# A change to a kernel

A Trainium2 kernel in raw Bass. Each change is traced through the code before it is run; then its result is given, and at the end why.

## The inputs

From the reference program:

~~~python
D_MODEL = 1024
BATCH = 1
SEQ = 512
DEPTH = 1
DEC_BATCH = 8
DEC_SEQ = 1
PAST_LEN = 256
PAGE_SIZE = 128
SSD_EXPAND = 2
D_INNER = SSD_EXPAND * D_MODEL
SSD_HEAD_DIM = 64
SSD_HEADS = D_INNER // SSD_HEAD_DIM
SSD_GROUPS = 4
SSD_HPG = SSD_HEADS // SSD_GROUPS
SSD_STATE = 128
SSD_CONV = 4
SSD_CONV_DIM = D_INNER + 2 * SSD_GROUPS * SSD_STATE
SSD_CHUNK = 128
NSA_HEADS = 16
NSA_KV_HEADS = 4
NSA_GQ = NSA_HEADS // NSA_KV_HEADS
NSA_HEAD_DIM = 64
CMP_LEN = 32
CMP_STRIDE = 16
CMP_RATIO = CMP_LEN // CMP_STRIDE
CMP_HIDDEN = 2 * NSA_HEAD_DIM
SEL_BLOCK = 64
SEL_TOPN = 16
SEL_FORCE = 1.0e4
WINDOW = 512
QUERY_BLOCK = 128
MEM_TOKENS = 256
MEM_HEADS = 4
MEM_HEAD_DIM = 256
D_FF = 2816
FFN_CONV = 3
ROPE_THETA = 10000.0
EPS = 1e-6
N_BRANCH = 3
IN_SIZES = (D_INNER, SSD_CONV_DIM, SSD_HEADS, NSA_HEADS * NSA_HEAD_DIM,
            6 * NSA_KV_HEADS * NSA_HEAD_DIM, 3 * NSA_HEADS, MEM_HEADS * MEM_HEAD_DIM,
            N_BRANCH * D_MODEL)
D_IN_PROJ = sum(IN_SIZES)
~~~

The reference program's inputs, by name, type and shape:

~~~text
x_prompt: float32 [1, 512, 1024]
x_sample: float32 [8, 1, 1024]
cache_nsa_cmp_k: float32 [1, 20, 128, 4, 64]
cache_nsa_cmp_v: float32 [1, 20, 128, 4, 64]
cache_nsa_sel_k: float32 [1, 20, 128, 4, 64]
cache_nsa_sel_v: float32 [1, 20, 128, 4, 64]
state_nsa_win_k: float32 [1, 8, 256, 4, 64]
state_nsa_win_v: float32 [1, 8, 256, 4, 64]
state_ssd_conv: float32 [1, 8, 3, 3072]
state_ssd: float32 [1, 8, 32, 64, 128]
cache_mem_k: float32 [1, 8, 256, 4, 256]
cache_mem_v: float32 [1, 8, 256, 4, 256]
state_ffn_conv: float32 [1, 8, 2, 5632]
page_table: int32 [8, 2]
mem_prompt: float32 [1, 256, 1024]
norm_mix: float32 [1, 1024]
w_in: float32 [1, 1024, 11856]
b_merge: float32 [1, 3, 1024]
ssd_conv_w: float32 [1, 4, 3072]
ssd_conv_b: float32 [1, 3072]
ssd_dt_bias: float32 [1, 32]
ssd_a_log: float32 [1, 32]
ssd_d: float32 [1, 32]
ssd_norm: float32 [1, 2048]
w_ssd_o: float32 [1, 2048, 1024]
nsa_q_norm: float32 [1, 64]
nsa_k_norm: float32 [1, 3, 64]
cmp_k_pe: float32 [1, 32, 64]
cmp_k_w1: float32 [1, 2048, 128]
cmp_k_w2: float32 [1, 128, 64]
cmp_v_pe: float32 [1, 32, 64]
cmp_v_w1: float32 [1, 2048, 128]
cmp_v_w2: float32 [1, 128, 64]
w_nsa_o: float32 [1, 1024, 1024]
mem_norm: float32 [1, 1024]
w_mem_kv: float32 [1, 1024, 2048]
mem_q_norm: float32 [1, 256]
mem_k_norm: float32 [1, 256]
w_mem_o: float32 [1, 1024, 1024]
w_out: float32 [1, 1024, 1024]
norm_ffn: float32 [1, 1024]
w_up: float32 [1, 1024, 5632]
ffn_conv_w: float32 [1, 3, 5632]
ffn_conv_b: float32 [1, 5632]
w_down: float32 [1, 2816, 1024]
~~~

## The kernel

This version passes the check below. Parts that the changes do not touch are left out, as marked.

~~~python
from contextlib import ExitStack
import numpy as np
import concourse.bass as bass
from concourse import mybir
F32 = mybir.dt.float32
F32R = mybir.dt.float32r
BF16 = mybir.dt.bfloat16
I32 = mybir.dt.int32
ACT = mybir.ActivationFunctionType
ALU = mybir.AluOpType
AX_X = mybir.AxisListType.X
P = 128
D_MODEL = 1024
SEQ = 512
DEC = 8
COLS = SEQ + DEC
PAST = 256
PAGE = 128
PAGES = PAST // PAGE
KC = D_MODEL // P
TT = SEQ // P
D_INNER = 2048
DI = D_INNER // P
SSD_HEADS = 32
GROUPS = 4
HPG = SSD_HEADS // GROUPS
HEAD_P = 64
STATE = 128
CONV = 4
XBC = (D_INNER + 2 * GROUPS * STATE) // P
HEADS = 16
KV = 4
GQ = HEADS // KV
HD = 64
CMP_LEN = 32
CMP_STRIDE = 16
NCP = SEQ // CMP_STRIDE - 1
NCS = PAST // CMP_STRIDE - 1
MEM = 256
# ... lines 40 to 48 left out
SAMPLE = slice(SEQ, COLS)
class Order:
    def __init__(self, eng, sem):
        self.eng, self.sem, self.base, self.n = eng, sem, 0, 0
# ... lines 53 to 55 left out
    def settle(self):
        self.eng.wait_ge(self.sem, self.base + self.n)
    def enter(self, i, per, first=0):
        self.start, self.per = self.base + self.n - first * per, per
# ... lines 60 to 63 left out
class Stage:
# ... lines 65 to 67 left out
    def sb(self, name, shape, dt=F32):
        return self.ctx.enter_context(self.nc.sbuf_tensor(name, shape, dt))
    def here(self):
        return -(-self.nc.sbuf_base // 32) * 32
    def over(self, name, shape, dt, offset):
        return self.nc.alloc_sbuf_tensor_at(name, shape, dt, offset=offset)
    def ps(self, name, shape):
        return self.ctx.enter_context(self.nc.psum_tensor(name, shape, F32))
    def sem(self, name):
        sem = self.nc.alloc_semaphore(name)
        Stage.taken.append(sem)
        return sem
    @staticmethod
    def hold(semaphores):
        for sem in semaphores:
# ... lines 83 to 96 left out
class SplitWeights:
    def __init__(self, s, name, w_dram, raw=None, rings_of=None):
        self.w, self.kin, self.tiles = w_dram, w_dram.shape[2], w_dram.shape[0]
        self.per = -(-self.kin // KC)
# ... lines 101 to 106 left out
        self.landed = [s.sem(f"{name}_landed{u}") for u in range(2)]
# ... lines 108 to 157 left out
    def write_high(self, act, i, b):
        q = i * (2 * self.per) + b
        act.wait_ge(self.landed[b % 2], 16 * (i * self.per + (b // 2 + 1)))
        if isinstance(q, int) and q < 2:
            act.copy(self.ring[:, b % 2, 0], self.raw[:, b % 2]).then_inc(self.high, 1)
            return
        act.wait_ge(self.used, q - 1)
        act.copy(self.ring[:, b % 2, 0], self.raw[:, b % 2]).then_inc(self.high, 1)
# ... lines 166 to 239 left out
def norm_columns(nc, name, src, src_dram, dst, gain, ones, eps, chunks, parts, width, following):
    with ExitStack() as ctx:
# ... lines 242 to 248 left out
        landed = s.sem(name + "_landed")
# ... lines 250 to 302 left out
def project_ssd(nc, d, c, tiles_of_c, h, zt, zt_at, xbct, xbct_at, tails, conv_s, dt_raw, gates_raw, w, results, scratch, seg, rows_landed, masked):
# ... lines 304 to 309 left out
    with ExitStack() as ctx:
# ... lines 311 to 334 left out
        dve_order, stored, silu_done = s.sem("ssd_dve"), s.sem("ssd_stored"), s.sem("ssd_silu_done")
# ... lines 336 to 490 left out
        def _(dve):
            o = Order(dve, dve_order)
            dve.memset(pad[:, :, 0:CONV - 1], 0.0).then_inc(evacuated, 2)
            def split_chunk(k):
                dve.wait_ge(high, k + 1)
                dve.tensor_tensor(h[:, 1, k, :], n2[:, k % 2, :], h[:, 0, k, :].bitcast(F32), ALU.subtract).then_inc(
                    low, 1)
            dve.wait_ge(first_landed, 16)
            for k in range(KC):
                dve.wait_ge(plain_high, k + 1)
                dve.scalar_tensor_tensor(out=plain[:, 1, k, :], in0=x[:, k, :], scalar=c["norm_mix"][:, k:k + 1],
                                         in1=plain[:, 0, k, :].bitcast(F32), op0=ALU.mult, op1=ALU.subtract).then_inc(
                    plain_low, 1)
                if k:
# ... lines 505 to 507 left out
                    dve.tensor_tensor(sq_sum, sq_sum, sq[:, k % 2, :], ALU.add).then_inc(gathered, 1)
            def plain_tile(t):
                w.finished(dve, t // 2, t % 2)
                dve.tensor_tensor(halves(zt[:, t, :]), pp[:, t % 2, :, 0:HALF], halves(r[:]), ALU.mult).then_inc(evacuated, 1)
            dve.wait_ge(scaled, 1)
            dve.wait_ge(lone_used, 1)
            rows = slice(GATE_ROW, GATE_ROW + 3 * HEADS)
# ... lines 515 to 535 left out
            def convolve(t, b, q):
# ... lines 537 to 550 left out
                dve.tensor_copy(at(tails, t), pad[:, b, SEQ:SEQ + CONV - 1]).then_inc(convolved, 1)
# ... lines 552 to 562 left out
GATE_ROW = 64
class StepSizes:
    def __init__(self, s, d, c, dt_raw, ec, wend, cdec, log_dt_cum, dtr, dxs, scratch, pct, pex):
        H = SSD_HEADS
        self.d, self.c, self.dt_raw, self.dxs = d, c, dt_raw, dxs
        self.ec, self.wend, self.cdec, self.log_dt_cum, self.dtr = ec, wend, cdec, log_dt_cum, dtr
# ... lines 569 to 571 left out
        self.both = s.sb("dt_both", [H, 2, DEC])
# ... lines 573 to 585 left out
    def dve_all(self, dve):
        H = SSD_HEADS
        c, dt_raw, dxs, both, dtar, dts, dta = self.c, self.dt_raw, self.dxs, self.both, self.dtar, self.dts, self.dta
        t, ab, e, sq, p, a, cum, dend = (self.t, self.ab, self.e, self.sq, self.p, self.a, self.cum, self.dend)
        wend, log_dt_cum, dtr, cumt = self.wend, self.log_dt_cum, self.dtr, self.cumt
# ... lines 591 to 613 left out
        dve.tensor_copy(both[:, 0, :], dts[:, SAMPLE]).then_inc(ready, 1)
# ... lines 615 to 630 left out
    def act_b(self, act):
        act.wait_ge(self.dve_order, 2)
        act.activation(self.e[:], self.ab[:], ACT.Exp, scale=-1.0).then_inc(self.act_order, 1)
    def act_c(self, act):
        act.wait_ge(self.ready, 1)
        act.activation(self.both[:, 1, :], self.dta[:, SAMPLE], ACT.Exp).then_inc(self.act_order, 1)
    def act_d(self, act):
# ... lines 638 to 641 left out
        act.activation(self.log_dt_cum[:], self.log_dt_cum[:], ACT.Ln).then_inc(self.exped, 1)
        act.dma_start(self.d["cum_rows"].rearrange("k (h i) -> h k i", h=SSD_HEADS),
                      self.cumt[:].rearrange("h (k i) -> h k i", k=TT)).then_inc(self.rows_stored, 16)
    def pe_rows(self, pe):
        H = SSD_HEADS
        pe.wait_ge(self.ready, 1)
        for n, src in enumerate((self.dts, self.dta)):
            for k in range(TT):
                mm = pe.transpose(self.ptr[:, n, k, :], src[:, k * P:(k + 1) * P], self.c["ident"][0:H, 0:H])
        mm.then_inc(self.pe_order, 1)
    def pe_sums(self, pe):
        tri, ones = self.c["tri"], self.c["ones"]
        pe.wait_ge(self.ready, 2)
        rows = self.dtar[:]
        pe.matmul(self.psum[:, 0], tri[:], rows, start=True, stop=True)
        pe.matmul(self.psum[:, 1], ones[:], rows, start=True, stop=True)
        for k in range(TT):
            mm = pe.matmul(self.pct[0:SSD_HEADS, k * P:(k + 1) * P], self.dtar[:, k], tri[:],
                           start=True, stop=True)
        mm.then_inc(self.pe_order, 1)
        pe.wait_ge(self.act_order, 3)
        pe.wait_ge(self.expand_landed, 16)
        for k in range(DI):
# ... lines 665 to 690 stand in the diff
            "p (u k n) -> p u k n", u=TT, k=HC)
        pcb = s.ps("sc_pcb", [P, 4, P])
        px = s.ps("sc_px", [P, HPG, HEAD_P])
        pyd = s.ps("sc_pyd", [P, HPG, HEAD_P])
        pyo = s.ps("sc_pyo", [P, HPG, HEAD_P])
# ... lines 696 to 710 stand in the diff
        def slot_of(v):
            return (v + AHEAD // 2) % AHEAD
        def where(v):
            g, k = divmod(v, TT)
            return g, k, slice(k * P, (k + 1) * P)
        def of_state(name, v):
            g, k, _ = where(v)
            h0 = (k % 2) * HC
            return d[name][g * 2 + k // 2, :, h0:h0 + HC, :]
        @block.sync
        def _(sp):
            def load_rows(v):
                g, k, _ = where(v)
                sp.dma_start(seg[:, slot_of(v)].rearrange("p a b -> p (a b)"),
                             d["cum_rows"][k:k + 1, g * HPG * P:(g + 1) * HPG * P].broadcast_to([P, HPG * P])).then_inc(rows_landed[v % AHEAD], 16)
            for v in range(TT):
                if v >= FIRST_ROWS:
                    load_rows(v)
                sp.dma_start(ring[:, v], of_state("ssd_state", v)).then_inc(landed[v], 16)
            for v in range(STEPS):
# ... lines 731 to 742 stand in the diff
            sp.wait_ge(state_done, STEPS)
            sp.dma_start(d["out_p_ssd"], state[:]).then_inc(prompt_stored, 16)
            for k in range(TT):
                sp.wait_ge(stored[k], 16 * GROUPS)
            sp.wait_ge(prompt_stored, 16)
        @block.gpsimd
        def _(pool):
            def hide_future(v):
# ... lines 751 to 764 stand in the diff
                zk = zt[:, g * XC:(g + 1) * XC, pos]
                pool.tensor_tensor(zk, zk, yx[:, v % 2], ALU.mult).then_inc(gated, 1)
            def scale(v):
                g, k, _ = where(v)
                pool.wait_ge(carried, v + 1)
                if k:
                    pool.wait_ge(state_done, v)
                    st = state[:, g].rearrange("p (a b) -> p a b", a=HPG)
                    pool.tensor_tensor(st, st, cdec[:, k, g * HPG:(g + 1) * HPG].unsqueeze(2).broadcast_to(
                        [P, HPG, HEAD_P]), ALU.mult).then_inc(scaled, 1)
            def weigh_first(v):
                g, k, _ = where(v)
# ... lines 777 to 779 left out
                pool.tensor_tensor(xend[:, v % 2, 0:BY_POOL], xt[:, v % 2, 0:BY_POOL],
                                   wend[:, k, g * HPG:g * HPG + BY_POOL].unsqueeze(2).broadcast_to([P, BY_POOL, HEAD_P]),
                                   ALU.mult).then_inc(weighed, 1)
            def mix(v):
                pool.wait_ge(taken, v + 1)
                pool.wait_ge(exped, v + 1)
                if v >= 2:
# ... lines 787 to 796 stand in the diff
                scale(v)
# ... lines 798 to 810 stand in the diff
            def front(v):
                g, k, pos = where(v)
                b, cc = xbct[:, DI + g, pos], xbct[:, DI + GROUPS + g, pos]
                if v:
                    pe.wait_ge(ready, v)
                pe.matmul(pcb[:, 0, :], b, cc, start=True, stop=True)
                pe.transpose(pcb[:, 1, :], b, c["ident"][:])
                for j in range(XC):
# ... lines 819 to 838 stand in the diff
                    front(v + 1)
                if v:
                    turn_y(v - 1)
                    pe.wait_ge(state_done, v)
                pe.wait_ge(ready, v + 1)
                pe.wait_ge(weighed, v + 1)
                mm = pe.matmul(pst[:].rearrange("p a b -> p (a b)"), br[:, v % 2, 1, :],
                               xend[:, v % 2].rearrange("p a b -> p (a b)"), start=True, stop=True)
                if k:
                    mm = pe.matmul(pyo[:].rearrange("p a b -> p (a b)"), xbct[:, DI + GROUPS + g, pos], state[:, g],
# ... lines 849 to 852 left out
                pe.wait_ge(mixed_up, v + 1)
                for e in range(HPG):
                    mm = pe.matmul(pyd[:, e, :], m[:, v % 2, e, :], xt[:, v % 2, e, :], start=True, stop=True)
# ... lines 856 to 860 left out
        def _(act):
            act.preload_act_table(ACT.Exp)
            def times_d(v):
# ... lines 864 to 866 left out
                for j in range(XC):
                    ins = act.activation(yx[:, v % 2, j, :], xbct[:, g * XC + j, pos], ACT.Copy,
                                         scale=c["ssd_d"][:, g * XC + j:g * XC + j + 1])
                ins.then_inc(weighed_d, 1)
            def decays(v):
                g, k, _ = where(v)
                act.wait_ge(masked, v + 1)
                for e in range(HPG):
                    at_e = seg[:, slot_of(v), e, :]
                    ins = act.activation(at_e, at_e, ACT.Exp, bias=log_dt_cum[:, k, g * HPG + e:g * HPG + e + 1])
                ins.then_inc(exped, 1)
            def take_front(v):
                g, k, _ = where(v)
                act.wait_ge(fronted, v + 1)
                if v >= 2:
# ... lines 882 to 912 stand in the diff
            def of_heads(t, v, first=0):
                g, k, _ = where(v)
                return t[:, k, g * HPG + first:(g + 1) * HPG].unsqueeze(2).broadcast_to([P, HPG - first, HEAD_P])
            def weigh(v):
                dve.wait_ge(taken, v + 1)
# ... lines 918 to 939 stand in the diff
                o.settle()
            def add_dx(v):
                dve.wait_ge(turned, v + 1)
                dve.wait_ge(weighed_d, v + 1)
                dve.tensor_tensor(yx[:, v % 2], yx[:, v % 2], pt, ALU.add).then_inc(gained, 1)
            def take_in(v):
                g, k, _ = where(v)
                dve.wait_ge(multiplied, v + 1)
                st = state[:, g].rearrange("p (a b) -> p a b", a=HPG)
                if k:
                    o(dve.tensor_tensor(y[:], pyo[:], of_heads(ec, v), ALU.mult))
                    o.settle()
                    dve.tensor_tensor(y[:], y[:], pyd[:], ALU.add).then_inc(y_done, 1)
                    dve.wait_ge(scaled, g * (TT - 1) + k)
                    dve.tensor_tensor(st, st, pst[:], ALU.add).then_inc(state_done, 1)
                else:
# ... lines 956 to 961 stand in the diff
                if v == 0:
                    weigh(0)
                    step(0)
                    read_state(0)
                    weigh(1)
                else:
                    step(v)
                    add_dx(v - 1)
                    read_state(v)
                    if v + 1 < STEPS:
                        weigh(v + 1)
                take_in(v)
            add_dx(STEPS - 1)
            dve.wait_ge(sample_x, 2)
            dve.tensor_tensor(xd[:], xd[:], y_s[:].rearrange("p s k -> p k s"), ALU.add).then_inc(sample_x, 1)
            dve.wait_ge(sample_x, 3)
            dve.tensor_tensor(zt[:, :, SAMPLE], zt[:, :, SAMPLE], xd[:], ALU.mult)
def merge_ssd(nc, d, c, zt, r, h, mixed, w, following):
# ... lines 980 to 983 left out
    with ExitStack() as ctx:
# ... lines 985 to 989 left out
        po = s.ps("ms_po", [P, 2, 2, 512])
# ... lines 991 to 1008 left out
        def _(pe):
# ... lines 1010 to 1013 left out
            pe.wait_ge(summed, DI)
# ... lines 1015 to 1026 left out
        def _(act):
            act.preload_act_table(ACT.Sigmoid)
            def square(k):
                if k >= 3:
                    act.wait_ge(summed, k - 1)
                act.activation(sq[:, k % 2, :] if k else acc[:], zt[:, k, :], ACT.Square).then_inc(squared, 1)
            def take_high(k):
                act.wait_ge(gained, k + 1)
                act.copy(split[:, 0, k, :], zt[:, k, :]).then_inc(high, 1)
# ... lines 1036 to 1049 left out
            act.activation(r[:], r[:], ACT.Exp, scale=-0.5).then_inc(r_ready, 1)
# ... lines 1051 to 1056 left out
        def _(dve):
            dve.memset(r[0:1, 0:1], 0.0).then_inc(evacuated, 2)
            dve.memset(r[0:1, 1:2], 0.0).then_inc(summed, 1)
            def take_low(k):
                dve.wait_ge(high, k + 1)
                dve.tensor_tensor(split[:, 1, k, :], zt[:, k, :], split[:, 0, k, :].bitcast(F32), ALU.subtract).then_inc(
                    low, 1)
            for k in range(DI):
                dve.wait_ge(squared, k + 1)
                dve.tensor_scalar(zt[:, k, :], zt[:, k, :], c["ssd_norm"][:, k:k + 1], None, ALU.mult).then_inc(gained, 1)
                if k:
                    dve.wait_ge(summed, k)
                    dve.tensor_tensor(acc[:], acc[:], sq[:, k % 2, :], ALU.add).then_inc(summed, 1)
# ... lines 1070 to 1073 left out
            with dve.Fori(0, KC // 2) as i:
                for u in range(2):
# ... lines 1076 to 1080 left out
                    dve.tensor_tensor(halves(m), po[:, u, :, 0:HALF], halves(m), ALU.mult).then_inc(evacuated, 1)
# ... lines 1082 to 1087 left out
class CompressedPages:
    def __init__(self, s, d):
        self.d = d
        self.rows = s.sb("cp_rows", [P, 2, DEC * PAGES, KV, CMP_STRIDE // 2, PAGE // CMP_STRIDE])
        self.table = s.sb("cp_table", [1, DEC * PAGES], I32)
        self.table_landed = s.sem("cp_table_landed")
        self.landed = [s.sem("cp_landed_" + x) for x in "kv"]
    def load_table(self, sp):
        sp.dma_start(self.table[:], self.d["page_table"]).then_inc(self.table_landed, 16)
    def load(self, sp, n):
# ... lines 1098 to 1101 left out
        for kind, pool in enumerate(pools):
            sp.dma_start(self.rows[:, kind, n], pool[bass.ds(page, 1)].rearrange("a p k l n -> (a p) k l n")
                         ).then_inc(self.landed[kind], 16)
def project_nsa(nc, d, c, h, qk, vt, tables, pages, w, end, pos, laid):
    with ExitStack() as ctx:
# ... lines 1107 to 1115 left out
        evacuated, stored, squared, summed, logged, scaled, normed = (s.sem("nq_" + x) for x in (
# ... lines 1117 to 1130 left out
        def _(sp):
# ... lines 1132 to 1146 left out
            sp.dma_start(d["out_k"], qk[:, NQ:NR, :]).then_inc(stored, 16)
# ... lines 1148 to 1220 left out
def compress_rows(nc, d, c, qk, kct, vcp, vcs, vt, gates_raw, vr, gates, gates_s, pages, scratch, rows_stored, pos, laid):
# ... lines 1222 to 1224 left out
    CHUNKS = PAST // CMP_STRIDE
# ... lines 1226 to 1228 left out
    with ExitStack() as ctx:
# ... lines 1230 to 1255 left out
        rows = [(slice(i * P, (i + 1) * P), P) for i in range(TT)] + [(SAMPLE, DEC)]
# ... lines 1257 to 1366 left out
        def _(dve):
# ... lines 1368 to 1376 left out
            def join(kind):
# ... lines 1378 to 1381 left out
                half = CHUNKS // PAGES
# ... lines 1383 to 1403 left out
def attend_prompt(nc, d, c, qk, vr, gates, kct, vcp, ot, kt_sel, vt, v_landed, following):
    PAIRS = KV // 2
    JOBS = [None] + [(i, (b,)) for i in (3, 2) for b in range(2)] + [(i, (0, 1)) for i in (1, 0)]
# ... lines 1407 to 1410 left out
    with ExitStack() as ctx:
# ... lines 1412 to 1415 left out
        pt = s.sb("ap_pt", [P, 2, 2, SEQ])
# ... lines 1417 to 1470 left out
        def _(pool):
            def copy(g, ch):
                pool.tensor_tensor(qs[:, ch, :], at(qk, g + ch * GQ)[:, PROMPT],
                                   c["neg_scale"][:].broadcast_to([P, SEQ]), ALU.mult).then_inc(copied, 1)
            def scale(g, ch, j):
# ... lines 1476 to 1491 left out
            pool.tensor_copy(eye[:], c["ident"][:]).then_inc(walled, 1)
# ... lines 1493 to 1497 left out
        def _(pe):
            ident = c["ident"]
            def score(g, ch, j, first=False):
# ... lines 1501 to 1505 left out
                if j == 0:
                    for i in range(TT):
                        for h in range(2):
                            half, u = slice(h * HD, (h + 1) * HD), 2 * ch + h
                            mm = pe.matmul(psS[:, slot(ch, j), h, i * 32:i * 32 + NCP], qs[half, ch, i * P:(i + 1) * P],
                                           kct[half, u * NCP:(u + 1) * NCP], start=True, stop=True)
                else:
# ... lines 1513 to 1517 left out
                    for m, b in enumerate(bs):
                        for h in range(2):
                            half = slice(h * HD, (h + 1) * HD)
# ... lines 1521 to 1587 left out
        def _(dve):
# ... lines 1589 to 1641 left out
            def evacuate(g, ch, j, first=False):
# ... lines 1643 to 1646 left out
                rows, w = (slice(0, NCP), SEQ) if j == 0 else (slice(0, P), len(JOBS[j][1]) * width(j))
# ... lines 1648 to 1683 left out
            per = o.n - before
# ... lines 1685 to 1691 left out
        def _(act):
            act.preload_act_table(ACT.Exp)
            def weights(g, ch, j, first=False):
# ... lines 1695 to 1702 left out
                for m, b in enumerate(bs):
                    for h in range(2):
                        ins = act.activation(pr[:, h, b, OFF[i]:OFF[i + 1]], of_scores(ch, j)[:, h, m, :], ACT.Exp,
                                             scale=-1.0, bias=nb[:, i, h, b:b + 1],
# ... lines 1707 to 1724 left out
MC = D_MODEL // P
MD = D_MODEL // MEM_HEADS
HALVES = MD // P
MEM_SCALE = MD ** -0.5
SLOTS = 4
class Ring:
    def __init__(self, raw, ring):
        self.raw, self.ring = raw, ring
def merge_nsa(nc, d, c, w, qk, vr, gates_s, kct, vcs, ot, split, kt, vt, v_landed, h, mixed, mem, squares, mem_split,
# ... lines 1734 to 1738 left out
    with ExitStack() as ctx:
# ... lines 1740 to 1761 left out
        po = banks[:, 6, 0:KV * HD]
# ... lines 1763 to 1969 left out
        def _(dve):
# ... lines 1971 to 2035 left out
            for ch in range(2):
                for par in range(2):
                    half = slice(par * HD, (par + 1) * HD)
# ... lines 2039 to 2065 left out
        following.begun = True
def project_mem(nc, d, c, h, mem, mk, mvt, mv, qm, w, ring, landed, following, spare):
    KB = MEM // P
    TILES = 3 * MC
    HEADS_K, JOBS = MEM_HEADS, 2 * MEM_HEADS
    FIRST_V = 2 * MC
    with ExitStack() as ctx:
        s = Stage(nc, ctx)
        sq = spare[:, 0:HALVES * COLS].rearrange("p (a n) -> p a n", a=HALVES)
        both = spare[:, HALVES * COLS:(HALVES + 1) * COLS]
# ... lines 2076 to 2081 left out
        rows_done, rows_out, stored = s.sem("mp_rows"), s.sem("mp_rows_out"), s.sem("mp_stored")
# ... lines 2083 to 2123 left out
        def _(pe):
            def rows(t):
# ... lines 2126 to 2150 left out
        def _(act):
            act.preload_act_table_set("natural_log_exp_and_others")
            for q in range(TILES):
# ... lines 2154 to 2163 left out
                if j is not None:
# ... lines 2165 to 2169 left out
                    act.activation(r[:, 0:width].rearrange("p (a n) -> p a n", a=n), pss[:, 0:n, 0:width // n], ACT.Ln,
                                   scale=1.0 / MD, bias=c["eps"][:, 0:1]).then_inc(logged, 1)
# ... lines 2172 to 2207 left out
        following.begun = True
def memory_branch(nc, d, c, h, om, both, mk, mv, qm, mixed, mixed_split, w, ring, landed, following, gate, spare):
    KB = MEM // P
    QUERIES = 2 * P
    JOBS = MEM_HEADS * TT // 2
    BEFORE = KC - 2
    with ExitStack() as ctx:
# ... lines 2215 to 2268 left out
        def _(pe):
            ident = c["ident"]
# ... lines 2271 to 2302 left out
            def sample(n):
                q, rows, dst = n % DEC, qd if n < DEC else wd, sample_scores if n < DEC else sample_values
# ... lines 2305 to 2485 left out
        following.begun = True
def finish_layer(nc, d, c, h, x, split, act_t, w_out, w_up, w_down, spare, end):
    with ExitStack() as ctx:
# ... lines 2489 to 2501 left out
        po, pd, total = pp[:, 0], pp[:, 0], pp[:, 1, 1]
# ... lines 2503 to 2507 left out
        evacuated, convolved, silued, dve_order, state_landed, stored, made, out_high, out_low = (
# ... lines 2509 to 2583 left out
        def _(act):
# ... lines 2585 to 2592 left out
            def take_high(t):
                act.wait_ge(added, t + 1)
                act.activation(h[:, 0, t, :], x[:, t, :], ACT.Copy, scale=c["norm_ffn"][:, t:t + 1]).then_inc(high, 1)
# ... lines 2596 to 2610 left out
            act.activation(r[:], r[:], ACT.Exp, scale=-0.5).then_inc(scaled, 1)
# ... lines 2612 to 2616 left out
            def join(t, u):
                act.wait_ge(made, t + 1)
                act.copy(act_t[:, 0, bass.ds(t, 1), :].rearrange("p a n -> p (a n)"), sil[:, u, :]).then_inc(out_high, 1)
            def first_tap(t, u):
# ... lines 2621 to 2626 left out
                act.copy(conv_s[:, bass.ds(t, 1), :, :].rearrange("p a m (s k) -> p (a m) s k", k=FCONV)[
                    :, :, :, FCONV - 1], pad[:, u, :, FCONV - 1 + SEQ:]).then_inc(tapped, 1)
# ... lines 2629 to 2651 left out
        def _(dve):
            o = Order(dve, dve_order)
            dve.wait_ge(src_high, 1)
            dve.tensor_tensor(split[:, 1, KC - 1, :], x[:, KC - 1, :], split[:, 0, KC - 1, :].bitcast(F32),
                              ALU.subtract).then_inc(src_low, 1)
            dve.memset(pad[:, :, :, 0:FCONV - 1], 0.0).then_inc(evacuated, 2)
            dve.memset(acc[:], 0.0).then_inc(convolved, 2)
            def gather(t):
# ... lines 2660 to 2662 left out
                dve.tensor_tensor(sq_sum[:], sq_sum[:], sq[:, t % 2, :], ALU.add).then_inc(gathered, 1)
            def split_chunk(k):
                dve.wait_ge(high, k + 1)
                dve.scalar_tensor_tensor(out=h[:, 1, k, :], in0=x[:, k, :], scalar=c["norm_ffn"][:, k:k + 1],
                                         in1=h[:, 0, k, :].bitcast(F32), op0=ALU.mult, op1=ALU.subtract).then_inc(low, 1)
            for t in range(KC):
# ... lines 2669 to 2672 left out
                dve.tensor_tensor(halves(x[:, t, :]), po[:, t % 2, :, 0:HALF], halves(x[:, t, :]), ALU.add).then_inc(
# ... lines 2674 to 2686 left out
            def write_lo(t, u):
                dve.wait_ge(out_high, t + 1)
                hi, lo = (act_t[:, n, bass.ds(t, 1), :].rearrange("p a n -> p (a n)") for n in range(2))
                dve.tensor_tensor(lo, sil[:, u, :], hi.bitcast(F32), ALU.subtract).then_inc(out_low, 1)
# ... lines 2691 to 2735 left out
            with dve.Fori(0, KC // 2) as i:
                for u in range(2):
                    t = i * 2 + u
                    w_down.finished(dve, i, u)
                    dve.tensor_tensor(halves(at(x, t)), pd[:, u, :, 0:HALF], halves(at(x, t)), ALU.add).then_inc(
# ... lines 2741 to 2763 left out
def build_layer(nc, d):
    both = (PROMPT, SAMPLE)
    Stage.taken.clear()
    with ExitStack() as whole:
# ... lines 2768 to 2772 left out
        h = top.sb("h", [P, 2, KC, COLS], F32R)
        mixed, gates_raw = top.sb("mixed", [P, KC, COLS]), top.sb("gates_raw", [3 * HEADS, COLS])
        chunk = 4 * KC * P
        ring_at = (nc.sbuf_usable_end - 6 * chunk) // 32 * 32
        shared = Ring(top.over("mm_raw", [P, 2, KC, P], F32, ring_at + 4 * chunk),
                     top.over("mm_ring", [P, 2, 2, KC, P], F32R, ring_at))
        with ExitStack() as ctx:
# ... lines 2780 to 2786 stand in the diff
                xbct = s.sb("xbct", [P, XBC, COLS])
                raw_at = ring_at + 4 * chunk
                tails = s.over("ssd_tails", [P, XBC, CONV - 1], F32, raw_at)
                conv_s = s.over("ssd_conv_s", [P, XBC, DEC, CONV], F32, raw_at + chunk)
                seg = s.over("sc_seg", [P, TT, HPG, P], F32, ring_at)
                rows_landed, masked = [s.sem(f"sc_rows_landed{u}") for u in range(TT)], s.sem("sc_masked")
                dt_at = s.here()
                dt_raw = s.sb("dt_raw", [SSD_HEADS, COLS])
                ec, wend, cdec, log_dt_cum, dtr = (s.sb("t_" + n, [P, TT, SSD_HEADS]) for n in (
                    "ec", "wend", "cdec", "log_dt_cum", "dtr"))
                dxs = s.sb("dxs", [P, DI, 2, DEC])
                with ExitStack() as rings:
                    w = SplitWeights(Stage(nc, rings), "ssd", d["w_ssd"], raw=raw_slots(mixed))
# ... lines 2800 to 2806 stand in the diff
            ot = s.sb("ot", [P, KC, COLS])
            with ExitStack() as inner:
                s = Stage(nc, inner)
                nsa = {n: s.sb("c_" + n, shape) for n, shape in NSA_CONSTANTS.items()}
                qk_at = s.here()
                qk = s.sb("qk", [P, SV, COLS])
                vr = s.sb("vr", [P, TT + 1, 2 * KV * HD])
                gates, gates_s = s.sb("gates", [P, TT, 3 * HEADS]), s.sb("gates_s", [ROWS, 3])
                kct, vcp, vcs = s.sb("kct", [P, CMP_P + CMP_S]), s.sb("vcp", [P, KV, HD]), s.sb("vcs", [P, KV, HD])
                c.update(nsa)
                with ExitStack() as rows:
                    vt = Stage(nc, rows).sb("vt", [P, 4, COLS])
                    pages = CompressedPages(Stage(nc, rows), d)
                    pos, laid = Stage(nc, rows).sb("cm_pos", [P, 2, CMP_STRIDE]), s.sem("cm_laid")
                    stored = project_nsa(nc, d, c, h, qk, vt, nsa, pages, w_qk, ring_at, pos, laid)
                    compress_rows(nc, d, c, qk, kct, vcp, vcs, vt, gates_raw, vr, gates, gates_s, pages, ot, stored, pos, laid)
# ... lines 2823 to 2838 left out
            with ExitStack() as branch:
# ... lines 2840 to 2850 left out
                spare = s.sb("mem_spare", [P, 2 * KC * MEM])
                ring = s.sb("mem_ring", [P, SLOTS, MC, MEM])
                landed = [s.sem(f"mem_landed{u}") for u in range(SLOTS)]
# ... lines 2854 to 2875 left out
    n, _, k, _ = a.shape
# ... lines 2877 to 2879 left out
def constants():
# ... lines 2881 to 2896 left out
    own = (sq[:, None, None] == np.arange(DEC)[None, None, :]) & (hd[:, None, None] // GQ == np.arange(KV)[None, :, None])
    return {
        "ident": np.eye(P, dtype=f), "ident2": np.tile(np.eye(SSD_HEADS, dtype=f), (2, 1)), "ones": np.ones((P, P), f),
# ... lines 2900 to 2930 left out
    first = np.zeros((D_MODEL, P), np.float32)
# ... lines 2932 to 3025 left out
~~~

## The check

Each version is built for the chip and then run in the instruction-level simulator with its race detector on. The run must end, and the outputs must be finite and agree with the reference within bounds. A version can fail by a data race, a semaphore race, a deadlock, NaN or inf, wrong values, a read of memory that it has not written, or a refusal by the build. The simulator fills memory that was never written with NaN and refuses most reads of bytes that still belong to an earlier tile. The race detector takes semaphore waits and drains, with what follows from them, as order. Queue order serves between TensorE's matmuls and transposes, except in the row-tile case below; on another engine it does not order a compute instruction's write after an earlier compute instruction's read, whatever the distance. It also counts as data races, when nothing orders them, two engines on one PSUM bank and 32-partition quadrant, reads included; two matmuls from different row tiles of one tiling mode into one bank and quadrant; and two Pool instructions in which different Q7 cores both read or both write the same 16 partitions, the cores being counted from each operand's start partition. A wait on an engine's compute instruction covers its earlier compute instructions. Most reads of SBUF or PSUM bytes last written under another tensor's name are refused, padding included.

## Change 1, to the kernel above

~~~diff
--- before.py
+++ after.py
@@ -665,26 +665,40 @@
             mm = pe.matmul(self.pex[:, k * 2 * DEC:(k + 1) * 2 * DEC], self.expand[:, k * P:(k + 1) * P],
                            self.both[:].rearrange("p a b -> p (a b)"), start=True, stop=True)
         mm.then_inc(self.pe_order, 1)
-def scan(nc, d, c, xbct, zt, dxs, ec, wend, cdec, log_dt_cum, scratch, y_at, seg, ring_at, following, conv_stored, rows_landed, masked, spare):
+def scan(nc, d, c, xbct, zt, dxs, ec, wend, cdec, log_dt_cum, scratch, y_at, seg, ring_at, following, conv_stored, rows_landed, masked, spare, spare_at):
     W = HPG * HEAD_P
     XC = W // P
     HC = DI // 2
     G2 = GROUPS // 2
     STEPS = GROUPS * TT
     AHEAD = 4
+    STACK = 4 * DEC
     BY_POOL = HPG // 2
     with ExitStack() as ctx:
         s = Stage(nc, ctx)
         br = s.sb("sc_br", [P, 2, 2, P])
+        m_at = s.here()
         m = s.sb("sc_m", [P, 2, HPG, P])
+        bc_parts = s.over("sc_bc_parts", [P, 2 * GROUPS, 4, 2, DEC], F32R, m_at + 4 * HPG * P)
         xt = s.sb("sc_xt", [P, 2, HPG, HEAD_P])
         xend = s.sb("sc_xend", [P, 2, HPG, HEAD_P])
         y = s.over("sc_y", [P, HPG, HEAD_P], F32, y_at)
         yx = s.sb("sc_yx", [P, 2, XC, P])
         state = s.sb("sc_state", [P, GROUPS, W])
-        diag = s.sb("sc_diag", [P, 2, 2, G2, STATE])
+        b_rows = s.sb("sc_b_rows", [P, GROUPS, STATE], F32R)
+        b_own = s.sb("sc_b_own", [P, 2, G2, STATE], F32R)
+        own_of, own = s.sb("sc_own_of", [P, DEC]), s.sb("sc_own", [P, DEC], F32R)
+        hc_at = s.here()
         hc = s.sb("sc_hc", [P, HC, STATE])
-        xdt_s = s.sb("sc_xdt_s", [P, DI, DEC])
+        x_parts = s.over("sc_x_parts", [P, DI, 2, 2, DEC], F32R, hc_at)
+        xdt_s = s.over("sc_xdt_s", [P, DI, DEC], F32, hc_at + 4 * DI * 4 * DEC)
+        raw_at = ring_at + 16 * KC * P
+        x_first = s.over("sc_x_first", [P, 4, P], F32R, raw_at + 512)
+        x_second = s.over("sc_x_second", [P, 3, P], F32R, raw_at + 512 + 16 * P)
+        x_last = s.over("sc_x_last", [P, P], F32R, spare_at + 4 * DI * DEC)
+        c_rows = [s.over(f"sc_c_rows{u}", [P, G2, STATE], F32R, c_at) for u, c_at in enumerate(
+            (spare_at + 4 * DI * DEC + 4 * P, raw_at + 4 * KC * P + 4 * XBC * DEC * CONV))]
+        x_rows = [x_first[:, i] for i in range(4)] + [x_second[:, i] for i in range(3)] + [x_last[:]]
         y_s, xd = s.sb("sc_y_s", [P, DEC, DI]), spare[:, 0:DI * DEC].rearrange("p (k s) -> p k s", k=DI)
         assert nc.sbuf_base <= ring_at, (nc.sbuf_base, ring_at)
         ring = scratch[:].rearrange("p a b -> p (a b)")[:, 0:TT * HC * STATE].rearrange(
@@ -696,15 +710,17 @@
         pst = s.ps("sc_pst", [P, HPG, HEAD_P])
         pbs = s.ps("sc_pbs", [P, 2, G2, STATE])
         xb = s.ps("sc_xb", [P, 2, 4, STATE])
-        pt = pyd[:].rearrange("p a b -> p (a b)").rearrange("p (j n) -> p j n", j=XC)
+        pt, po = (t[:].rearrange("p a b -> p (a b)").rearrange("p (j n) -> p j n", j=XC) for t in (pyd, pyo))
         exped, fronted, taken, ready, mixed_up = (s.sem("sc_" + x) for x in (
             "exped", "fronted", "taken", "ready", "mixed_up"))
         carried, multiplied, scaled, y_done, state_done = (s.sem("sc_" + x) for x in (
             "carried", "multiplied", "scaled", "y_done", "state_done"))
         turned, weighed_d, gained, gated, weighed, dve_order = (s.sem("sc_" + x) for x in (
             "turned", "weighed_d", "gained", "gated", "weighed", "dve"))
-        diag_ready, on_rows, outer, stepped, read_out = (s.sem("sc_" + x) for x in (
-            "diag_ready", "on_rows", "outer", "stepped", "read_out"))
+        selected, on_rows, faded, stepped, read_out = (s.sem("sc_" + x) for x in (
+            "selected", "on_rows", "faded", "stepped", "read_out"))
+        parts_high, parts_low, spread, tables = (s.sem("sc_" + x) for x in (
+            "parts_high", "parts_low", "spread", "tables"))
         landed, stored = [s.sem(f"sc_landed{u}") for u in range(TT)], [s.sem(f"sc_stored{u}") for u in range(TT)]
         sample_x, prompt_stored = s.sem("sc_sample_x"), s.sem("sc_prompt_stored")
         block = ctx.enter_context(nc.Block())
@@ -731,12 +747,13 @@
                 if v + AHEAD < STEPS:
                     sp.wait_ge(mixed_up, v + 1)
                     load_rows(v + AHEAD)
-                if v + AHEAD == STEPS:
+                sp.wait_ge(read_out, v + 1)
+                sp.dma_start(of_state("out_s_ssd", v), ring[:, v % TT]).then_inc(stored[v % TT], 16)
+                if v + 2 == STEPS:
                     sp.wait_ge(conv_stored, 32)
+                    sp.wait_ge(on_rows, STEPS)
                     for b in range(2):
                         following.load_piece(sp, 0, b)
-                sp.wait_ge(read_out, v + 1)
-                sp.dma_start(of_state("out_s_ssd", v), ring[:, v % TT]).then_inc(stored[v % TT], 16)
                 if v + TT < STEPS:
                     sp.wait_ge(stored[v % TT], 16 * (v // TT + 1))
                     sp.dma_start(ring[:, v % TT], of_state("ssd_state", v + TT)).then_inc(landed[v % TT], 16)
@@ -751,14 +768,16 @@
                 pool.wait_ge(rows_landed[v % AHEAD], 16 * (v // AHEAD + 1))
                 pool.affine_select(out=seg[:, slot_of(v)], in_=seg[:, slot_of(v)], pattern=[[0, HPG], [1, P]],
                                    compare_op=ALU.is_ge, fill=NEG, base=0, channel_multiplier=-1).then_inc(masked, 1)
-            def diagonals(v):
-                g, k, _ = where(v)
-                col = SEQ + g * 2 + k // 2
-                for n in range(2):
-                    first = DI + n * GROUPS + (k % 2) * G2
-                    ins = pool.tensor_tensor(diag[:, v % 2, n], c["ident"][:].unsqueeze(1).broadcast_to([P, G2, P]),
-                                             xbct[:, first:first + G2, col:col + 1].broadcast_to([P, G2, P]), ALU.mult)
-                ins.then_inc(diag_ready, 1)
+            def select(v):
+                if v < 2:
+                    pool.wait_ge(tables, 2)
+                else:
+                    pool.wait_ge(on_rows, v - 1)
+                first, sample = (v % 2) * G2, v // 2
+                rows = slice(0, 2 * STACK)
+                pool.tensor_tensor(b_own[rows, v % 2], b_rows[rows, first:first + G2].bitcast(F32),
+                                   own_of[rows, sample:sample + 1].unsqueeze(2).broadcast_to([2 * STACK, G2, STATE]),
+                                   ALU.mult).then_inc(selected, 1)
             def gate(v):
                 g, k, pos = where(v)
                 pool.wait_ge(gained, v + 1)
@@ -787,10 +806,10 @@
                     pool.wait_ge(multiplied, v - 1)
                 pool.tensor_tensor(m[:, v % 2], seg[:, slot_of(v)], br[:, v % 2, 0, :].unsqueeze(1).broadcast_to(
                     [P, HPG, P]), ALU.mult).then_inc(mixed_up, 1)
-            diagonals(0)
-            diagonals(1)
             weigh_first(0)
+            select(0)
             mix(0)
+            select(1)
             for v in range(STEPS):
                 if v:
                     gate(v - 1)
@@ -798,13 +817,12 @@
                 if v + 1 < STEPS:
                     weigh_first(v + 1)
                     mix(v + 1)
-                if v + 2 == STEPS:
+                if v + 1 == STEPS:
                     pool.wait_ge(mixed_up, STEPS)
                     following.write_low_of(pool, 0, 0)
                 if v + 2 < STEPS:
                     hide_future(v + 2)
-                    pool.wait_ge(on_rows, v + 1)
-                    diagonals(v + 2)
+                    select(v + 2)
             gate(STEPS - 1)
         @block.tensor
         def _(pe):
@@ -819,20 +837,43 @@
                     mm = pe.transpose(px[:, 2 * j:2 * j + 2, :].rearrange("p a b -> p (a b)"),
                                       xbct[:, g * XC + j, pos], c["ident"][:])
                 mm.then_inc(fronted, 1)
+            def spread_sample():
+                pe.wait_ge(parts_low, 1)
+                for n in range(2 * GROUPS):
+                    mm = pe.transpose(xb[0:2 * STACK, n // GROUPS, n % GROUPS, :],
+                                      bc_parts[:, n].rearrange("p a b s -> p (a b s)").bitcast(F32), c["ident"][:])
+                mm.then_inc(spread, 1)
+                pe.wait_ge(parts_low, 2)
+                for n in range(DI // 2):
+                    mm = pe.transpose((pt, po)[n // 4][0:2 * STACK, n % 4, :], x_parts[:, 2 * n:2 * n + 2].rearrange(
+                        "p k a b s -> p (k a b s)").bitcast(F32), c["ident"][:])
+                mm.then_inc(spread, 1)
             def rows_of_sample(v):
-                pe.wait_ge(diag_ready, v + 1)
+                half, sample = v % 2, v // 2
                 if v:
-                    pe.wait_ge(read_out, v)
-                pe.matmul(pbs[:].rearrange("p a b n -> p (a b n)"), c["ones"][:],
-                          diag[:, v % 2].rearrange("p a b n -> p (a b n)"), start=True, stop=True).then_inc(on_rows, 1)
+                    pe.wait_ge(stepped, v)
+                else:
+                    pe.wait_ge(tables, 7)
+                pe.wait_ge(selected, v + 1)
+                for n in range(HC):
+                    rows = slice(n % 2 * STACK, (n % 2 + 1) * STACK)
+                    pe.matmul(xb[:, n % 2, n // 2, :], x_rows[half * 4 + n // 2][rows],
+                              b_own[rows, v % 2, n // (HC // G2), :], start=True, stop=True)
+                if v >= 2:
+                    pe.wait_ge(read_out, v - 1)
+                pe.matmul(pbs[:, v % 2].rearrange("p b n -> p (b n)"),
+                          own[0:2 * DEC, sample:sample + 1].broadcast_to([2 * DEC, P]),
+                          c_rows[half][0:2 * DEC].rearrange("p b n -> p (b n)"),
+                          start=True, stop=True).then_inc(on_rows, 1)
             def turn_y(v):
                 pe.wait_ge(y_done, v + 1)
                 for j in range(XC):
                     mm = pe.transpose(pt[:, j, :], y[:, 2 * j:2 * j + 2, :].rearrange("p a b -> p (a b)"),
                                       c["ident"][:])
                 mm.then_inc(turned, 1)
+            front(0)
+            spread_sample()
             rows_of_sample(0)
-            front(0)
             for v in range(STEPS):
                 g, k, pos = where(v)
                 if v + 1 < STEPS:
@@ -882,31 +923,30 @@
                     act.wait_ge(multiplied, v - 1)
                 act.copy(br[:, v % 2], pcb[:, 0:2, :])
                 act.copy(xt[:, v % 2], px[:]).then_inc(taken, 1)
-            def outers(v):
-                g, k, _ = where(v)
-                act.wait_ge(on_rows, v + 1)
-                if v:
-                    act.wait_ge(stepped, v)
+            def fade(v):
+                act.wait_ge(landed[v % TT], 16 * (v // TT + 1))
                 for n in range(HC):
-                    ch = (k % 2) * HC + n
-                    ins = act.activation(xb[:, n // 4, n % 4, :], pbs[:, 0, n // (HC // G2)], ACT.Copy,
-                                         scale=xdt_s[:, ch, g * 2 + k // 2:g * 2 + k // 2 + 1])
-                ins.then_inc(outer, 1)
+                    ch, sample = (v % 2) * HC + n, v // 2
+                    ins = act.activation(ring[:, v % TT, n, :], ring[:, v % TT, n, :], ACT.Copy,
+                                         scale=dxs[:, ch, 1, sample:sample + 1])
+                ins.then_inc(faded, 1)
+            act.copy(bc_parts[:, :, :, 0, :], xbct[:, DI:DI + 2 * GROUPS, SAMPLE].unsqueeze(2).broadcast_to(
+                [P, 2 * GROUPS, 4, DEC])).then_inc(parts_high, 1)
             act.wait_ge(sample_x, 1)
+            act.copy(x_parts[:, :, 0], xdt_s[:].unsqueeze(2).broadcast_to([P, DI, 2, DEC])).then_inc(parts_high, 1)
             take_front(0)
             decays(0)
-            outers(0)
+            fade(0)
             for v in range(STEPS):
                 if v + 1 < STEPS:
                     take_front(v + 1)
                     decays(v + 1)
                 times_d(v)
                 if v + 1 < STEPS:
-                    outers(v + 1)
-                if v + 2 >= STEPS:
-                    b = v + 2 - STEPS
-                    act.wait_ge(mixed_up, (STEPS - 1, STEPS - AHEAD + 1)[b])
-                    following.write_high(act, 0, b)
+                    fade(v + 1)
+            act.wait_ge(mixed_up, STEPS - 1)
+            for b in range(2):
+                following.write_high(act, 0, b)
         @block.vector
         def _(dve):
             o = Order(dve, dve_order)
@@ -918,22 +958,17 @@
                 dve.tensor_tensor(xend[:, v % 2, BY_POOL:HPG], px[:, BY_POOL:HPG], of_heads(wend, v, BY_POOL),
                                   ALU.mult).then_inc(ready, 1)
             def step(v):
-                g, k, _ = where(v)
-                dve.wait_ge(landed[v % TT], 16 * (v // TT + 1))
-                ch0, col = (k % 2) * HC, g * 2 + k // 2
-                decay = dxs[:, ch0:ch0 + HC, 1, col:col + 1].broadcast_to([P, HC, STATE])
-                o(dve.tensor_tensor(ring[:, v % TT], ring[:, v % TT], decay, ALU.mult))
-                o.settle()
-                dve.wait_ge(outer, v + 1)
-                dve.tensor_tensor(ring[:, v % TT], ring[:, v % TT], xb[:].rearrange("p a b n -> p (a b) n"),
-                                  ALU.add).then_inc(stepped, 1)
+                dve.wait_ge(faded, v + 1)
+                dve.wait_ge(on_rows, v + 1)
+                rows = ring[:, v % TT].rearrange("p (b a) n -> p b a n", a=2)
+                dve.tensor_tensor(rows, rows, xb[:].rearrange("p a b n -> p b a n"), ALU.add).then_inc(stepped, 1)
             def read_state(v):
                 g, k, _ = where(v)
                 dve.wait_ge(stepped, v + 1)
                 per = HC // G2
                 for n in range(G2):
                     ins = dve.tensor_tensor(hc[:, n * per:(n + 1) * per], ring[:, v % TT, n * per:(n + 1) * per],
-                                            pbs[:, 1, n].unsqueeze(1).broadcast_to([P, per, STATE]), ALU.mult)
+                                            pbs[:, v % 2, n].unsqueeze(1).broadcast_to([P, per, STATE]), ALU.mult)
                 ins.then_inc(read_out, 1)
                 dve.wait_ge(read_out, v + 1)
                 o(dve.tensor_reduce(y_s[:, g * 2 + k // 2, (k % 2) * HC:(k % 2 + 1) * HC], hc[:], AX_X, ALU.add))
@@ -956,6 +991,24 @@
                     dve.tensor_copy(y[:], pyd[:]).then_inc(y_done, 1)
                     dve.tensor_copy(st, pst[:]).then_inc(state_done, 1)
             dve.tensor_tensor(xdt_s[:], xbct[:, 0:DI, SAMPLE], dxs[:, :, 0, :], ALU.mult).then_inc(sample_x, 1)
+            o(dve.tensor_reduce(own_of[:], c["ident"][:].rearrange("p (a s) -> p s a", s=DEC), AX_X, ALU.add))
+            o.settle()
+            dve.tensor_copy(own[:], own_of[:]).then_inc(tables, 1)
+            dve.wait_ge(parts_high, 1)
+            dve.tensor_tensor(bc_parts[:, :, :, 1, :], xbct[:, DI:DI + 2 * GROUPS, SAMPLE].unsqueeze(2).broadcast_to(
+                [P, 2 * GROUPS, 4, DEC]), bc_parts[:, :, :, 0, :].bitcast(F32), ALU.subtract).then_inc(parts_low, 1)
+            dve.wait_ge(parts_high, 2)
+            dve.tensor_tensor(x_parts[:, :, 1], xdt_s[:].unsqueeze(2).broadcast_to([P, DI, 2, DEC]),
+                              x_parts[:, :, 0].bitcast(F32), ALU.subtract).then_inc(parts_low, 1)
+            dve.wait_ge(spread, 1)
+            both_rows = slice(0, 2 * STACK)
+            dve.tensor_copy(b_rows[both_rows], xb[both_rows, 0]).then_inc(tables, 1)
+            for u in range(2):
+                dve.tensor_copy(c_rows[u][0:2 * DEC], xb[0:2 * DEC, 1, u * G2:(u + 1) * G2]).then_inc(tables, 1)
+            dve.wait_ge(spread, 2)
+            dve.tensor_copy(x_first[both_rows], pt[both_rows]).then_inc(tables, 1)
+            dve.tensor_copy(x_second[both_rows], po[both_rows, 0:3]).then_inc(tables, 1)
+            dve.tensor_copy(x_last[both_rows], po[both_rows, 3]).then_inc(tables, 1)
             dve.tensor_tensor(xd[:], xbct[:, 0:DI, SAMPLE],
                               c["ssd_d"][:].unsqueeze(2).broadcast_to([P, DI, DEC]), ALU.mult).then_inc(sample_x, 1)
             for v in range(STEPS):
@@ -2780,7 +2833,8 @@
             s = Stage(nc, ctx)
             w_ssd_merge, w_qk = (SplitWeights(s, n, d[x], rings_of=shared) for n, x in (("ms", "w_ssd_merge"), ("nq", "w_qk")))
             zt_at = s.here()
-            zt, r = s.sb("zt", [P, DI, COLS]), s.sb("zr", [P, COLS])
+            zt, r_at = s.sb("zt", [P, DI, COLS]), s.here()
+            r = s.sb("zr", [P, COLS])
             with ExitStack() as inner:
                 s = Stage(nc, inner)
                 xbct_at = s.here()
@@ -2800,7 +2854,7 @@
                     stored = project_ssd(nc, d, c, tiles_of_c, h, zt, zt_at, xbct, xbct_at, tails, conv_s, dt_raw, gates_raw, w,
                                 (ec, wend, cdec, log_dt_cum, dtr, dxs),
                                 mixed[0:SSD_HEADS].rearrange("p a b -> p (a b)")[:, D_INNER:2 * D_INNER], seg, rows_landed, masked)
-                scan(nc, d, c, xbct, zt, dxs, ec, wend, cdec, log_dt_cum, mixed, dt_at, seg, ring_at, w_ssd_merge, stored, rows_landed, masked, r)
+                scan(nc, d, c, xbct, zt, dxs, ec, wend, cdec, log_dt_cum, mixed, dt_at, seg, ring_at, w_ssd_merge, stored, rows_landed, masked, r, r_at)
             merge_ssd(nc, d, c, zt, r, h, mixed, w_ssd_merge, w_qk)
         with ExitStack() as ctx:
             s = Stage(nc, ctx)
~~~

### Trace

Step 1. The hunks in order.
- `scan` signature, buffers: `STACK = 4 * DEC` = 32. `bc_parts` lies over slot 1 of `m`; `x_parts` and `xdt_s` lie over `hc`; `x_first`, `x_second` and `c_rows[1]` lie in the raw weight slots; `x_last` and `c_rows[0]` lie in `zr`. `b_rows`, `b_own`, `own_of` and `own` are new; `diag` goes.
- PSUM and semaphores: `po` views `pyo`. `selected`, `faded`, `parts_high`, `parts_low`, `spread` and `tables` are new; `diag_ready` and `outer` go.
- SP: the store moves ahead of the weight loads, which move to v = 14 and also wait on `on_rows`.
- Pool: `diagonals` becomes `select`; `write_low_of` moves to v = 15.
- PE: `spread_sample` is new; `rows_of_sample` writes `xb` and half of `pbs`; `front(0)` moves first.
- ACT: `outers` becomes `fade`; two part copies are added; `write_high` moves after the loop.
- DVE: `step` only adds; `read_state` reads `pbs[:, v % 2, n]`; a table prologue is added.
- `build_layer`: `r_at` is passed.

Step 2. Do the overlays fit? `m` has 4096 B per slot, and `bc_parts` takes 8·4·2·8·4 = 2048 B. `hc` is 4096 B; `x_parts` takes 0..2048 and `xdt_s` 2048..2560. In the raw region `tails` ends at 288, `x_first` is 512..2560, `x_second` 2560..4096, `conv_s` 4096..7168 and `c_rows[1]` 7168..8192, the end of the two raw slots. `zr` is 2080 B: `xd` 0..512, `x_last` 512..1024, `c_rows[0]` 1024..2048. They fit. The allocator loses `diag` (4096) and `xdt_s` (512) and gains 2048 + 2048 + 64, so it does not grow.

Step 3. Who overwrites the overlays? `mix(1)` writes `m` slot 1 after `taken` 2, which follows `fronted` 2, issued by PE after the spread transposes. `read_state(0)` writes `hc` after DVE passed `dve.wait_ge(spread, 2)`, which follows `parts_low` 2 and so the readers of `xdt_s`. The weight DMA at v = 14 waits `sp.wait_ge(on_rows, STEPS)`, after the last `x_rows` and `c_rows` reads. No disorder here.

Step 4. Are the values right? `bc_parts` turns into rows a·16 + part·8 + s. `x_parts` turns into 32 rows per channel, high in 0..15 and low in 16..31, each with two copies. A 32-row product therefore sums all four high/low products, and `own_of[p, s]` is 1 where p % 8 = s, so one sample remains. For v = 5: half 1, sample 2; n = 3 takes `x_rows[5]` rows 32..63, which is channel 11 = 8 + 3, with group index 3 // 4 = 0. That agrees with the removed `ch` and `col`. `step` regroups `xb[:, n % 2, n // 2]` to match.

Step 5. Different row tiles in one bank? Even n uses rows 0..31 and `xb` bank 0; odd n uses rows 32..63 and bank 1, since `xb[:, a]` is 4·128·4 = 2048 B. Separate banks.

Step 6. Do the prologue counts close? `tables` gets own 1, `b_rows` 2, `c_rows` 3 and 4, `x_first` 5, `x_second` 6, `x_last` 7. Pool waits 2 and PE waits 7. All come from DVE in order. PE's wait on 7 also puts the DVE reads of `xb`, `pt` and `po` before PE rewrites those banks. `select(v)` reuses a `b_own` slot after `on_rows` v−1, which is the use at v−2.

Step 7. Is PE kept off `pbs` while DVE reads it? `pbs` is `s.ps("sc_pbs", [P, 2, G2, STATE])`, 2·2·128·4 = 2048 B per partition. With `pcb`, `px`, `pyd`, `pyo` and `pst` at one bank each and `xb` at two, all eight banks are filled, so `pbs` is exactly one bank. The two halves chosen by `v % 2` share that bank and all four quadrants.

The old `rows_of_sample(v)` waited `pe.wait_ge(read_out, v)`, so every DVE read of the bank was over. The new one waits `stepped` v and `selected` v+1, then only
`if v >= 2: pe.wait_ge(read_out, v - 1)`
before the matmul into `pbs[:, v % 2]`.

First trip, v = 1: PE waits `stepped` 1 and `selected` 2, with no `read_out` wait. DVE's `read_state(0)` starts on the same event, `dve.wait_ge(stepped, v + 1)` = 1, and reads `pbs[:, 0, n]` twice. PE writes `pbs[:, 1]` meanwhile.

Middle trip, v = 7: PE needs `stepped` 7 and `read_out` 6, which covers `read_state(5)`. `read_state(6)` reads half 0 while PE writes half 1.

Last, v = 15: `read_out` 14 covers `read_state(13)`, and `read_state(14)` is open.

Step 8. Could another wait supply the order? The call in the PE loop stands in left-out lines, either after the `pyo` matmul or after the `pyd` matmuls of iteration v. Waits printed before either place are `ready` v+1, `weighed` v+1, `state_done` v, `y_done` v (through `turn_y(v - 1)`) and `mixed_up` v+1. In DVE's order (`step(v)`, `add_dx(v - 1)`, `read_state(v)`, `weigh(v + 1)`, `take_in(v)`), `state_done` v and `y_done` v come from `take_in(v - 1)` and `ready` v+1 from `weigh(v)`, all before `read_state(v)`. `select(v + 1)` waits `on_rows` v, also earlier. `mixed_up` v+1 rests on `taken`, `exped` and `multiplied`, none after `read_state(v)`. So no printed wait places `read_state(v)` before the `pbs` matmul of v+1. The Trainium skill's PSUM page says that a TensorE write and a VectorE read on one bank and quadrant collide even at disjoint columns, and that the guard must be by bank and quadrant, not by address.

Step 9. Remaining places. `fade` waits `landed`, and DVE waits `faded` before its add, so `ring` is ordered. In the ACT tail, `mixed_up` 15 frees `seg` slots 0 (v = 14) and 2 (v = 12), which the two high writes cover; Pool's low half lies on slot 1 (v = 15) and waits `mixed_up` 16. Deadlock: `rows_of_sample(15)` needs `stepped` 15, `selected` 16 and `read_out` 14, none of which depends on SP's load at v = 14; ACT and Pool then follow that load. No cycle appears. New operands sit in SBUF for Pool, and PE's new matmuls take F32R on both sides.

Step 10. Weighing. Arithmetic, overlays and counts hold. The fault is the halved `pbs` bank: from the second `rows_of_sample` on, a PE write and a DVE read of one bank and all its quadrants are unordered. A detector that goes by waits should report it whatever the timing. Nothing found comes before it. The forecast is a data race by PSUM bank conflict.

Verdict before the run: it fails with a data race (chance of passing: 4 in 100).

### Result

The version failed with a data race.

~~~text
PsumBankConflict: PSUM bank conflict (core 0): PE WRITE(sc_pbs) and the earlier DVE READ(sc_pbs) both use PSUM bank 5, partitions 0-31, and nothing orders them: the earlier instruction is DVE instruction #276 and engine PE is only synchronized with DVE instructions through #274.
Prior Instruction I-3407 : DVE TensorTensor out=[dt.float32@sc_hc_set+512:[[1024, 128], [1, 512]]] in=[dt.float32@mixed_set+512:[[4160, 128], [1, 512]], dt.float32@sc_pbs_set+128:[[512, 128], [0, 4], [1, 128]]] op=AluOpType.mult  update:S[sc_read_out]++1
Current Instruction I-2373 :  PE Matmult out=[dt.float32@sc_pbs_set+256:[[512, 128], [1, 256]]] in=[dt.float32r@sc_c_rows1_1933_set:[[256, 16], [1, 256]], dt.float32r@sc_own_set:[[8, 16], [0, 128]]] start_tensor_calc=True stop_tensor_calc=True tile_size=(32, 128) tile_position=(0, 0)  update:S[sc_on_rows]++1
~~~

## Trying a fix

Steps 7 and 8 found this: `sc_pbs_set+256` is the write of `pbs[:, 1]`, and DVE instruction #276 still reads `pbs[:, 0, 1]` in bank 5. PE's order reaches only #274. The repair is to wait `read_out` v before every later `pbs` matmul.

~~~diff
--- before.py
+++ after.py
@@ -860,6 +860,6 @@
                     pe.matmul(xb[:, n % 2, n // 2, :], x_rows[half * 4 + n // 2][rows],
                               b_own[rows, v % 2, n // (HC // G2), :], start=True, stop=True)
-                if v >= 2:
-                    pe.wait_ge(read_out, v - 1)
+                if v:
+                    pe.wait_ge(read_out, v)
                 pe.matmul(pbs[:, v % 2].rearrange("p b n -> p (b n)"),
                           own[0:2 * DEC, sample:sample + 1].broadcast_to([2 * DEC, P]),
~~~

`read_out` reaches v on the last `pbs` read of `read_state(v - 1)`, so the whole bank is quiet before PE writes either half. The removed code waited the same count. `read_state(14)` needs `landed` from SP's trip 10, so SP's wait on `on_rows` 16 at v = 14 closes no cycle. The `xb` matmuls keep their place before the wait. The remaining risk is a second fault among the overlays or left-out lines that this one hid. Chance of passing: 88 in 100.

The patched version passed the check.

The run confirms, under the check, that `read_out` v closes the race and hides no second fault; the patched version was not run on a chip. It cures the fault: both reads of `read_state(v - 1)` end before PE writes either half of the bank. Given up is the overlap of that `pbs` matmul, and of the PE instructions queued behind it, with those reads; within the call the `xb` matmuls still stand ahead of the `read_out` wait. No printed line shows the same slip elsewhere.

## Why change 1 failed

The deciding rule is the check's own and the Trainium skill's PSUM page's: PSUM is guarded by bank and quadrant, and disjoint columns do not help. Before the change, `pe.wait_ge(read_out, v)` stood ahead of the one `pbs` matmul and covered both reads. On a chip the two accesses, where they overlap in time, raise `PSUM_COLLISION` and mostly give wrong reads; how often they overlap here was not run.

The trace in hindsight. Step 7 decided it and holds: it sized `pbs` at 2048 B, counted eight full banks, and followed v = 1, where PE and DVE both start from `stepped` 1. The message shows that very trip. Recounted, v = 7 and v = 15 are also right: `read_out` 6 covers `read_state(5)` and 14 covers `read_state(13)`.

Step 8 rested on left-out lines, as it said, for where `rows_of_sample(v + 1)` is called; "only synchronized with DVE instructions through #274" settles that no hidden wait covers the second multiply.

The patched version keeps the overlays, row tiles, `tables` counts and weight-load waits of steps 2 to 6 and 9, and it passed, so those closures stand for the check.

To carry over. When a change double-buffers a PSUM tile by halves and relaxes the reader wait to two trips back, compute the bytes per half: halves in one 2 KiB bank and the same quadrants still need the previous trip's reads finished before TensorE writes.
